# A change to a kernel

A Trainium2 kernel in raw Bass. Each change is traced through the code before it is run; then its result is given, and at the end why.

## The inputs

From the reference program:

~~~python
D_MODEL = 2048
BATCH = 1
SEQ = 256
DEPTH = 2
DEC_BATCH = 8
DEC_SEQ = 8
PAST_LEN = 2048
PAGE_SIZE = 128
N_META = 16
EPS = 1e-6
MLSTM_HEADS = 4
MLSTM_DV = D_MODEL // MLSTM_HEADS
MLSTM_DK = MLSTM_DV // 2
MLSTM_CHUNK = 64
QK_WIDTH = MLSTM_HEADS * MLSTM_DK
V_WIDTH = MLSTM_HEADS * MLSTM_DV
MLSTM_IN_WIDTH = 2 * QK_WIDTH + 2 * V_WIDTH + 2 * MLSTM_HEADS
POOL_WINDOWS = (2, 4, 8, 16)
POOL_GROUPS = len(POOL_WINDOWS)
POOL_GROUP_DIM = D_MODEL // POOL_GROUPS
POOL_PAD = max(POOL_WINDOWS) - 1
D_FF = (8 * D_MODEL // 3 + 127) // 128 * 128
CONV_WIDTH = 3
CONV_PAD = CONV_WIDTH - 1
N_MLSTM_LAYERS = (DEPTH + 1) // 2
N_POOL_LAYERS = DEPTH // 2
kernel_name = 'mlstm_pool_hybrid_decode_step'
~~~

The reference program's inputs, by name, type and shape:

~~~text
x_prompt: float32 [1, 256, 2048]
x_sample: float32 [8, 8, 2048]
state_mlstm_C: float32 [1, 8, 4, 256, 512]
state_mlstm_n: float32 [1, 8, 4, 256]
state_mlstm_m: float32 [1, 8, 4]
state_pool: float32 [1, 8, 15, 2048]
state_ffn_conv: float32 [2, 8, 2, 5504]
meta_tokens: float32 [16, 2048]
norm_mix: float32 [2, 2048]
norm_ffn: float32 [2, 2048]
norm_final: float32 [2048]
w_mlstm_in: float32 [1, 2048, 6152]
b_mlstm_gate: float32 [1, 8]
g_mlstm_out: float32 [1, 2048]
w_mlstm_out: float32 [1, 2048, 2048]
w_pool: float32 [1, 4, 512, 512]
pool_scale: float32 [1, 2048]
w_up: float32 [2, 2048, 11008]
conv_w: float32 [2, 3, 5504]
conv_b: float32 [2, 5504]
w_down: float32 [2, 5504, 2048]
~~~

## The kernel

This version passes the check below. Parts that the changes do not touch are left out, as marked.

~~~python
from contextlib import ExitStack
import concourse.bass as bass
from concourse import mybir
F32 = mybir.dt.float32
F32R = mybir.dt.float32r
ALU = mybir.AluOpType
ACT = mybir.ActivationFunctionType
P = 128
D = 2048
KT = D // P
META, SEQ = 16, 256
NP = META + SEQ
NB, NS = 8, 8
T = NP + NB * NS
# ... lines 15 to 19 left out
FT = F // P
TOK = [(0, 128), (128, 128), (256, T - 256)]
TL = TOK[2][1]
PADW = 15
CW = 512
WARM = 22
SLOTS = 4
TA = 3 * 128
TWIN = 2 * 128 + 32
STRIPS, PER = 4, 2
X0, X1, X2, XW = 0, NP, NP + NP - 128, NP + NP - 128 + 128
SPANS = [(0, P), (P - PADW, P), (2 * P - 2 * PADW, T - 2 * P + 2 * PADW)]
OUTS = [(META - 2, P), (P, 2 * P - PADW), (2 * P - PADW, T)]
# ... lines 33 to 39 stand in the diff
N_PASS = FT // PASS_T
TAIL_T = FT - N_PASS * PASS_T
C_PASS = 4 * (KT // 2) + 4 * (PASS_T // 2)
LAST_T = PASS_T + TAIL_T
C_LAST = 6 * (KT // 2) + 4 * ((LAST_T + 1) // 2)
C_POOL = C_FFN0 + (N_PASS - 1) * C_PASS + C_LAST
C_FFN1 = C_POOL + 4 * 2
HB = 2 * N_PASS + 1
ROWS = 2 * NB + 2
C_END = C_FFN1 + (N_PASS - 1) * C_PASS + C_LAST
E_HEAD = 12 + 16
# ... lines 51 to 66 left out
        self.eng, self.sem, self.base, self.n = eng, sem, 0, 0
# ... lines 68 to 79 left out
def program(nc, I, O):
    with ExitStack() as ctx:
        def sb(name, shape, dt=F32):
            return ctx.enter_context(nc.sbuf_tensor(name, shape, dt))
        def sem(name):
            return ctx.enter_context(nc.semaphore(name))
        bank = [ctx.enter_context(nc.psum_tensor(f"bank{i}", [P, 512], F32)) for i in range(8)]
        SA, SB = bank[0:4], bank[4:8]
# ... lines 88 to 90 left out
        xh = sb("xh", [P, KT, T], F32R)
        xl = sb("xl", [P, KT, T], F32R)
        w_raw = sb("w_raw", [P, SLOTS, 2, CW])
        w_hi = sb("w_hi", [P, SLOTS, 2, CW], F32R)
        w_lo = sb("w_lo", [P, SLOTS, 2, CW], F32R)
        hh = sb("hh", [P, LAST_T, T], F32R)
        hl = sb("hl", [P, LAST_T, T], F32R)
        ident = sb("ident", [P, P])
        ones = sb("ones", [P, P])
        mask = sb("mask", [P, XW])
        par = sb("par", [P, 7 * KT])
# ... lines 102 to 162 left out
        xtok = view(0, 3 * D).rearrange("p (s n) -> p s n", n=D)
# ... lines 164 to 168 left out
        spent = view(9318, D // 2)
# ... lines 170 to 182 left out
        XT = [view(at, D, n) for at, (_, n) in zip((0, 3392, 5440), SPANS)]
        psto = view(7668, D, SPANS[2][1])
        mend = view(2880, 4 * (OUTS[2][1] - OUTS[2][0])).rearrange("p (f t) -> p f t", f=4)
        band, mixer, at = [], [], 9716
        for (c0, c1), (_, n) in zip(OUTS, SPANS):
            for tables in (band, mixer):
                tables.append(view(at, 4 * (c1 - c0), n).rearrange("p (w n) -> p w n", w=4))
                at += 4 * (c1 - c0)
        past = view(at, 4 * (OUTS[2][1] - OUTS[2][0]), NB * PADW).rearrange("p (w n) -> p w n", w=4)
        pbuf = view(13000, D, NB * PADW)
        ytok = view(7668, 3 * D).rearrange("p (s n) -> p s n", n=D)
        nsto = view(5620, DK, NB * H)
        npst = view(5876, DK, H)
        sums = {k: view(14758 if k == 1 else 15670, T) for k in range(1, 5)}
        def seqs(ap, pad=0):
            return ap.rearrange("p (b s) -> p b s", s=NS + pad)[:, :, pad:]
        raw_landed = [sem(f"raw_landed{s}") for s in range(SLOTS)]
        hi_done, lo_done, chunk_used = sem("hi_done"), sem("lo_done"), sem("chunk_used")
# ... lines 201 to 209 stand in the diff
        st_sq, st_squ = sem("square_ready"), sem("square_used")
        xh_done, xl_done = sem("xh_done"), sem("xl_done")
        ssq_ready, rms_mm, rt_ready, r_ready = sem("ssq_ready"), sem("rms_mm"), sem("rt_ready"), sem("r_ready")
        wgg_ready, gates_mm = sem("wgg_ready"), sem("gates_mm")
        row_abs, row_exp, row_ln, rows_ready = sem("row_abs"), sem("row_exp"), sem("row_ln"), sem("rows_ready")
        gcol_mm, gcol_a, gcol_em = sem("gcol_mm"), sem("gcol_a"), sem("gcol_em")
        mrow_ready, mb_ready, mb_read = sem("mrow_ready"), sem("mb_ready"), sem("mb_read")
        x_exp, pm_ready, qm_ready = sem("x_exp"), sem("pm_ready"), sem("qm_ready")
        s_ready, kt_ready, ps_ready, ktok_ready = sem("s_ready"), sem("kt_ready"), sem("ps_ready"), sem("ktok_ready")
        sig_done, vt_ready, vtok_high, vtok_low = sem("sig_done"), sem("vt_ready"), sem("vtok_high"), sem("vtok_low")
# ... lines 220 to 252 left out
        def _(sp):
            def chunk(c, k, parts):
                s = k % SLOTS
                if not (isinstance(c, int) and c + k < SLOTS):
                    sp.wait_ge(lo_done, c + (k - SLOTS + 1))
                for to, src in parts:
                    sp.dma_start(to(w_raw[:, s]), src).then_inc(raw_landed[s], 16)
            def by_row(w, k0, c0, n=CW):
                return [(lambda r, j=j: r[:, j, 0:n], w[:, bass.ds(k0 + j, 1), bass.ds(c0, n)].rearrange("p a n -> p (a n)"))
                        for j in range(2)]
            def one_row(w, k0, c0):
                return [(lambda r, j=j: r[:, 0, j * 256:j * 256 + 256],
                         w[:, bass.ds(k0, 1), bass.ds(c0 + j * 256, 256)].rearrange("p a n -> p (a n)"))
                        for j in range(2)]
            def x_piece(p):
                cols = PIECES[p]
                for rows, s, src in ((slice(0, META), 0, I["meta_tokens"]), (slice(META, P), 0, I["x_prompt"][0, 0:P - META]),
                                     (slice(0, P), 1, I["x_prompt"][0, P - META:2 * P - META]),
                                     (slice(0, META), 2, I["x_prompt"][0, 2 * P - META:SEQ]),
                                     (slice(META, TL), 2, I["x_sample"].rearrange("b s d -> (b s) d"))):
                    sp.dma_start(xtok[rows, s, cols], src[:, cols]).then_inc(in_x[p], 16)
# ... lines 274 to 286 stand in the diff
            with nc.allow_non_contiguous_dma(reason="40 gate biases and stabilisers"):
                sp.dma_start(bg[0:H, :], I["b_mlstm_gate"][0, 0:H].rearrange("(h a) -> h a", a=1)).then_inc(in_gate, 16)
                sp.dma_start(bg[32:32 + H, :], I["b_mlstm_gate"][0, H:2 * H].rearrange("(h a) -> h a", a=1)).then_inc(in_gate, 16)
                sp.dma_start(row[11][0:H, 0:NB], I["state_mlstm_m"][0].rearrange("b h -> h b")).then_inc(in_gate, 16)
            sp.dma_start(mb[:, :, :].rearrange("p b h -> p (b h)"),
                         I["state_mlstm_m"].rearrange("a b h -> a (b h)").to_broadcast([P, NB * H])).then_inc(in_gate, 16)
            qk_chunk(0, 0, 6)
            for i in range(2):
                sp.dma_start(ctok[:, 2 * i, :], I["conv_w"][i, 0:2].rearrange("j (k p) -> (j k) p", p=P)).then_inc(in_tab, 16)
                sp.dma_start(ctok[0:FT, 2 * i + 1, :], I["conv_w"][i, 2].rearrange("(k p) -> k p", p=P)).then_inc(in_tab, 16)
                sp.dma_start(ctok[FT:2 * FT, 2 * i + 1, :],
                             I["conv_b"][i].rearrange("(k p) -> k p", p=P)).then_inc(in_tab, 16)
            sp.dma_start(ntok, I["state_mlstm_n"][0].rearrange("b h k -> (b h) k")).then_inc(in_tab, 16)
            qk_chunk(0, 0, 7)
# ... lines 301 to 309 left out
            def head(h, c):
                if not isinstance(h, int):
                    for k in range(KT // 2):
                        qk_chunk(c, h, k)
# ... lines 314 to 350 left out
            def down(i, c, j, kd):
                k0 = 0
                for n in range(4):
                    if n == 0 and i == 0 and kd > PASS_T:
# ... lines 355 to 357 left out
                        sp.dma_start(psto, I["norm_mix"][1:2, :].to_broadcast([SPANS[2][1], D])).then_inc(in_gain, 16)
# ... lines 359 to 394 left out
                    sp.dma_start(to[:, q * 512:(q + 1) * 512], ytok[0:n, s, q * 512:(q + 1) * 512]).then_inc(stored, 16)
            sp.wait_ge(stored, 16 * (2 + 2 + 12))
            for b in range(NB):
                sp.wait_ge(c_stored[b], H * 16)
            sp.wait_ge(cst_stored, 16 * H)
            sp.wait_ge(tail_stored[0], 2 * 32 * (N_PASS + 1))
            sp.wait_ge(tail_stored[1], 2 * 32 * N_PASS)
        @block.tensor
        def _(pe):
            def split_products(out, kt, s, j, m, xhk, xlk, first, last):
                wh, wl = w_hi[:, s, j, m:m + P], w_lo[:, s, j, m:m + P]
# ... lines 406 to 413 stand in the diff
                    pe.wait_ge(lo_done, c + (k0 + i + 1))
                    if fresh:
                        fresh(2 * i)
                    for t in range(nt):
                        if i == 0 and free:
                            free(t)
                        if i == 0 and guard and t in guard:
                            pe.wait_ge(*guard[t])
                        for j in range(min(2, nkt - 2 * i)):
                            kt = 2 * i + j
                            mm_ = split_products(banks[t][:, c0:T], kt, s, j, t * P, xhi[:, kt, c0:T], xlo[:, kt, c0:T],
                                                 kt == 0, kt == nkt - 1)
                        if i == (nkt + 1) // 2 - 1 and t < nt - 1:
                            mm_.then_inc(acc_done, 1)
                    mm_.then_inc(chunk_used, 1)
            def after(e):
                return lambda t: pe.wait_ge(evac, e + (t + 1))
            def turned(n):
                if n % 3 < 2:
                    pe.wait_ge(st_ev, 2 + 2 * (n // 3) + n % 3)
# ... lines 434 to 450 stand in the diff
                turned(11)
                pe.wait_ge(wgg_ready, 1)
                for k in range(KT // 4):
                    for s in range(4):
                        kt = 4 * k + s
                        m_ = pe.matmul(SB[3][32 * s:32 * s + 32, 0:T], wgg[:, kt, :], x[:, kt, :], start=(k == 0),
                                       stop=(k == KT // 4 - 1), skip_group_check=True)
                m_.then_inc(gates_mm, 1)
            def row_scales():
                pe.wait_ge(rdiag_ready, 1)
                for s, (t0, n) in enumerate(TOK):
                    m_ = pe.matmul(SB[0][:, t0:t0 + n], ones[0:n, :], rdiag[0:n, s, 0:n], start=True, stop=True)
# ... lines 463 to 465 left out
            def parameters():
                pe.wait_ge(in_tab, 16 * 7)
                for i in range(2):
                    for s in range(2):
                        at = (2 * i + s) * 2 * FT
                        m_ = pe.transpose(SB[2][:, at:at + 2 * FT], ctok[:, 2 * i + s, :], ident[0:2 * FT, 0:2 * FT])
                m_.then_inc(st_tr, 1)
                for k in range(2):
                    m_ = pe.transpose(SB[3][:, k * 32:(k + 1) * 32], ntok[:, k * P:(k + 1) * P], ident[0:32, 0:32])
                m_.then_inc(st_tr, 1)
            pe.wait_ge(consts, 1)
            for _ in range(WARM):
# ... lines 478 to 483 stand in the diff
                pe.matmul(out, ones[:, :], sums[k], start=True, stop=True).then_inc(rms_mm, 1)
            def new_states(h, e):
                def products(r):
                    i, k = r // 2, r % 2
                    if r == 0:
                        pe.wait_ge(evac, e)
                        pe.wait_ge(wkb_ready, h + 1)
                    else:
                        pe.wait_ge(c_updated, 16 * h + 4 * r)
                    ks = slice(k * P, (k + 1) * P)
                    for n, (wk, vt) in enumerate(((wkb_h, vtok_h), (wkb_h, vtok_l), (wkb_l, vtok_h))):
                        for s in range(STRIPS):
                            own = slice(32 * s, 32 * s + 32)
# ... lines 497 to 499 left out
                return {at: (lambda r=r: products(r)) for r, at in enumerate((1, 2, 4, 5))}
            def head(h, c, e):
                first = h == 0
                def columns():
                    pe.wait_ge(rows_ready, 1)
                    pe.wait_ge(evac, e + 4)
                    for s in range(3):
                        cols = slice(s * P, s * P + P) if s < 2 else slice(0, P)
                        at = s * 8
                        pe.transpose(SA[1][:, at:at + 4], row[8][0:H, cols] if s < 2 else rpad[0], ident[0:H, 0:H])
                        m_ = pe.transpose(SA[1][:, at + 4:at + 8], mtrow[:, cols] if s < 2 else rpad[1], ident[0:H, 0:H])
                    m_.then_inc(gcol_mm, 1)
                    stabilisers(SA[3])
                def stabilisers(out):
                    pe.wait_ge(mrow_ready, h + 1)
                    pe.matmul(out[:, 0:T], ones[32:32 + H, :], mm[:, :], start=True, stop=True).then_inc(mb_ready, 1)
                def next_stabilisers():
# ... lines 517 to 523 stand in the diff
                else:
                    gemm(SA, c, 0, KT, 4, xh, xl, 0, free=after(e - 8), amid={**new_states(h - 1, e), 7: next_stabilisers})
                    guard = {t: (c_updated, 16 * h) for t in range(3)}
                    guard[3] = (mb_read, h + 1)
                def scores():
                    if first:
                        pe.wait_ge(gcol_a, 1)
                        pe.wait_ge(mb_read, 1)
                    pe.wait_ge(evac, e + 4)
                    for s, (out, t0, t1) in enumerate(((SA[0][:, X0:X1], 0, NP), (SA[0][:, X1:X2], P, NP),
                                                       (SA[3][:, 0:P], 2 * P, TA))):
                        for k in range(2):
                            m_ = pe.matmul(out, qk[:, 2 + k, s * P:(s + 1) * P], qk[:, k, t0:t1],
                                           start=(k == 0), stop=(k == 1))
                    m_.then_inc(s_ready, 1)
                    for k in range(2):
                        for s in range(3):
                            m_ = pe.transpose(SA[1 + k][:, s * P:(s + 1) * P], qk[:, 2 + k, s * P:(s + 1) * P], ident[:, :])
                    m_.then_inc(kt_ready, 1)
                def values():
                    pe.wait_ge(evac, e + 8)
                    for f in range(4):
                        for s in range(3):
                            m_ = pe.transpose(SB[f][:, s * P:(s + 1) * P], v[:, f, s * P:(s + 1) * P], ident[:, :])
# ... lines 548 to 584 left out
                def hidden():
                    pe.wait_ge(n_read, h + 1)
                    pe.wait_ge(hn_ready, 3 * h + 3)
                    for s, (t0, n) in enumerate(((0, P), (P, P), (2 * P, P))):
                        for f in range(4):
                            m_ = pe.transpose(SB[f][:, t0:t0 + n], hn[:, s, f * P:(f + 1) * P], ident[:, :])
                    m_.then_inc(ht_ready, 1)
                gemm(SB, c, 8, KT, 4, xh, xl, 0, free=None if first else after(e - 4), guard=guard,
                     amid={2: columns, 5: scores} if first else {2: scores})
                gemm(SA, c, 16, KT, 4, xh, xl, 0,
                     guard={0: (ps_ready, h + 1), 1: (ktok_ready, h + 1)},
                     amid={1: values, 3: own_numerators, 4: past_numerators, 7: hidden})
                pe.wait_ge(wkp_ready, h + 1)
                for k in range(2):
                    pe.wait_ge(evac, e + (8 + (3, 4)[k]))
                    for s in range(2):
                        ks = slice(k * P, (k + 1) * P)
                        weighted(SA[2 + k][:, :], wkp_h[:, s, ks], wkp_l[:, s, ks], s, s == 0, False)
                for n, (wk, vt) in enumerate(((wkp_h, vtok_h), (wkp_h, vtok_l), (wkp_l, vtok_h))):
                    for k in range(2):
                        tail = slice(32 * k, 32 * k + META)
# ... lines 606 to 608 left out
                guard = {2: (cst_ready, 2 * h + 1), 3: (cst_ready, 2 * h + 2)}
                for n in range(4):
                    gemm((SA, SB)[n % 2], c, 24 + 2 * n, 4, 4, hh, hl, 0,
                         free=after(e + 4 + 4 * n) if n >= 2 else None, guard=guard if n == 0 else None,
                         fresh=(lambda kt: pe.wait_ge(hl_ready, 4 * h + (kt + 2))) if n == 0 else None)
            def up(i, c, e, j, nq, nt):
                first = j == 0
                fresh = (lambda kt: pe.wait_ge(xl_done, (1 + i) * KT + kt + 2)) if first else None
                eb = 0
                k0 = 0
                for q in range(nq):
                    hj = i * HB + 2 * j + q
                    def history():
# ... lines 622 to 626 left out
                        pe.transpose(SB[2][:, 0:n], hb[0:n, :], ident[0:n, 0:n]).then_inc(hist_mm, 1)
                    amid = {} if q else {4: history}
                    if first and q == 0 and i == 0:
                        amid = {**new_states(H - 1, e), 7: history}
                    gemm(SA, c, k0, KT, nt, xh, xl, G0[i],
                         free=after(e + (eb - 8)), fresh=fresh if q == 0 else None,
                         guard={2: (tail_read, hj)} if q == 1 or j == N_PASS else None, amid=amid)
# ... lines 634 to 637 left out
                    guard = {} if q else {2: (hist_read, hj + 1)}
                    if first and q == 0:
                        guard[3] = (rt_ready, (2, 4)[i])
                    gemm(SB, c, k0, KT, nt, xh, xl, A0[i], free=after(e + (eb - 4)), guard=guard,
                         amid={4: lambda: tails(q, nt, hj + 1)})
                    k0 += KT // 2
                    eb += 2 * nt
            def down(i, c, e, j, n_q, nt, hj, amid_last=None):
                k0 = 0
                for n in range(4):
                    if n == 0:
                        free = lambda t: pe.wait_ge(evac, e - nt)
                    elif n == 1:
                        free = lambda t: pe.wait_ge(evac, e)
                    else:
                        free = after(e + (4 * n - 8))
                    gemm((SA, SB)[n % 2], c, k0, n_q, 4, hh, hl, A0[i], free=free, guard={2: (tail_read, hj)} if n == 0 else None,
                         fresh=(lambda kt: pe.wait_ge(hl_ready, 4 * H + i * FT + 8 * j + min(kt + 2, n_q))) if n == 0 else None,
                         amid={1: amid_last} if n == 3 and amid_last else None)
                    k0 += (n_q + 1) // 2
            def tails(q, nt, n):
                pe.wait_ge(last_ready, n)
                pe.transpose(SA[2][0:nt * ROWS, 0:P], last[:, q, 0:nt * ROWS], ident[:, :]).then_inc(tail_mm, 1)
            def turn(i):
                n, (c0, m) = i // 3, SPANS[i % 3]
# ... lines 663 to 669 left out
                for t in range(4):
                    m_ = pe.transpose(turn_bank[i][0:m, t * P:(t + 1) * P], x[:, 4 * n + t, c0:c0 + m], ident[:, :])
# ... lines 672 to 675 left out
            def pooling():
# ... lines 677 to 681 left out
                for s, (c0, m) in enumerate(SPANS):
                    out, cols, one = SB[3][0:m, s:s + 1], slice(c0, c0 + m), ones[:, 0:1]
                    pe.matmul(out, squares[2][:, 2, cols], one, start=True, stop=False)
                    used = pe.matmul(out, squares[2][:, 3, cols], one, start=False, stop=False)
                    m_ = pe.matmul(out, sums[2][:, cols], one, start=False, stop=True)
# ... lines 687 to 690 left out
                def mix(g):
# ... lines 692 to 697 left out
                    for t in range(4):
# ... lines 699 to 704 left out
                        ks = slice(kt * P, (kt + 1) * P)
# ... lines 706 to 710 left out
                def project(g):
                    free = [lambda t: pe.wait_ge(xt_read[(7 + t) % 2], (7 + t) // 2 + 1), lambda t: pe.wait_ge(pd_low, 13 + t),
                            after(E_POOL), after(E_POOL + 4)][g]
                    gemm((SA, SB)[g % 2], C_POOL, 2 * g, 4, 4, xh[:, 4 * g:4 * g + 4], xl[:, 4 * g:4 * g + 4], G0[1],
                         free=free, fresh=lambda kt: pe.wait_ge(pd_low, 4 * g + kt + 2))
# ... lines 716 to 719 left out
            def normalisers():
                pe.wait_ge(evac, E_END - 4)
                for k in range(2):
                    m_ = pe.transpose(SA[0][0:NB * H, k * P:(k + 1) * P], nT[:, k].rearrange("p b h -> p (b h)"), ident[:, :])
                m_.then_inc(no_mm, 1)
                for k in range(2):
                    m_ = pe.transpose(SA[1][0:H, k * P:(k + 1) * P], nP[:, k], ident[:, :])
# ... lines 727 to 740 left out
            for q in range(4):
                if q == 2:
# ... lines 743 to 745 left out
                    for s in range(3):
                        n = NB * NS if s == 2 else P
                        out, cols, one = SB[3][0:n, s:s + 1], slice(META + s * P, META + s * P + n), ones[:, 0:1]
                        pe.matmul(out, squares[4][:, 2, cols], one, start=True, stop=False)
                        pe.matmul(out, squares[4][:, 3, cols], one, start=False, stop=False)
                        m_ = pe.matmul(out, sums[4][:, cols], one, start=False, stop=True)
                    m_.then_inc(rms_mm, 1)
                for t in range(4):
                    kt = 4 * q + t
                    pe.wait_ge(y_ready, kt + 1)
                    for s in range(3):
# ... lines 757 to 767 left out
                        m_ = pe.transpose(YB[i % 8][0:n, t * P:(t + 1) * P], x[:, kt, META + s * P:META + s * P + n], ident[:, :])
# ... lines 769 to 771 left out
        def _(act):
            def hi(c, k):
# ... lines 774 to 777 left out
                if not (isinstance(c, int) and c + k < SLOTS):
                    act.wait_ge(chunk_used, c + (k - SLOTS + 1))
                nc.scalar.activation(w_hi[:, s], w_raw[:, s], ACT.Copy).then_inc(hi_done, 1)
# ... lines 781 to 783 left out
            def turned(i):
# ... lines 785 to 789 left out
                nc.scalar.activation(XT[s][:, n * CW:(n + 1) * CW], turn_bank[i][0:SPANS[s][1], :], ACT.Copy).then_inc(xt_read[0], 1)
            def hand_over(stage, n):
# ... lines 792 to 794 left out
                for kt in range(4 * n, 4 * n + 4):
                    act.wait_ge(evac, e + kt + 1)
                    if stage in (1, 3):
                        c0 = G0[stage // 2]
                        nc.scalar.activation(xh[:, kt, c0:], x[:, kt, c0:], ACT.Copy,
                                             scale=par[:, gain + kt:gain + kt + 1]).then_inc(xh_done, 1)
# ... lines 801 to 804 left out
                for kt in range(4 * n, 4 * n + 4):
                    g = par[:, gain + kt:gain + kt + 1]
                    if stage == 4 and n < 3:
                        act.wait_ge(st_sq, sq + kt + 1)
                        nc.scalar.activation(x[:, kt, META:], x[:, kt, META:], ACT.Copy, scale=g).then_inc(y_ready, 1)
            def first_squares(k0, k1):
                for kt in range(k0, k1):
                    if kt > 3:
                        act.wait_ge(st_squ, kt - 3)
                    nc.scalar.activation(squares[1][:, kt % 4], x[:, kt], ACT.Square).then_inc(st_sq, 1)
            def rms(ps, k):
                act.wait_ge(rms_mm, k)
                nc.scalar.activation(sums[k], ps[:, 0:T], ACT.Sqrt, bias=eps[:, :], scale=1.0 / D).then_inc(rt_ready, 1)
# ... lines 818 to 835 stand in the diff
                    nc.scalar.activation(spent[0:n, 0:cols.stop - cols.start], xtok[0:n, s, cols], ACT.Square,
                                         accum_out=parts[0:n, s, p:p + 1]).then_inc(row_sq, 1)
            at = 0
            for a in (I["norm_mix"], I["norm_ffn"], I["norm_final"].rearrange("(a n) -> a n", a=1), I["g_mlstm_out"],
                      I["pool_scale"]):
                n = a.shape[0] * KT
# ... lines 842 to 847 stand in the diff
            hi(0, 2)
            gather(1)
            x_high(1)
            hi(0, 3)
            gather(2)
            x_high(2)
            hi(0, 4)
            act.wait_ge(consts, 2)
            row_squares(0)
            hi(0, 5)
            row_squares(1)
            gather(3)
# ... lines 860 to 863 left out
            nc.scalar.activation(rtok[:, 1], rtok[:, 0], ACT.Sqrt, bias=eps[:, :], scale=1.0 / D).then_inc(rt_ready, 1)
            act.wait_ge(gates_mm, 1)
            nc.scalar.activation(gsum, SB[3][:, 0:T], ACT.Copy).then_inc(gates_read, 1)
# ... lines 867 to 878 left out
            def head(h, c, e):
# ... lines 880 to 885 left out
                else:
                    his(c, 10, 12)
                    act.wait_ge(gcol_a, 1)
                    nc.scalar.activation(gcol[:, :, 1], gcol[:, :, 1], ACT.Exp, scale=-1.0).then_inc(gcol_em, 1)
# ... lines 890 to 895 left out
                for k in range(2):
                    m_ = nc.scalar.activation(ktok[:, :, k * P:(k + 1) * P],
                                              SA[1 + k][:, 0:TA].rearrange("p (s n) -> p s n", n=P), ACT.Copy)
# ... lines 899 to 901 left out
                nc.scalar.activation(PS_h, PS, ACT.Copy).then_inc(ps_high, 1)
                his(c, 16, 20)
                for f in range(4):
                    act.wait_ge(vt_ready, 4 * h + f + 1)
                    nc.scalar.activation(vtok_h[:, :, f * P:(f + 1) * P],
                                         SB[f][:, 0:TA].rearrange("p (s n) -> p s n", n=P), ACT.Copy).then_inc(vtok_high, 1)
# ... lines 908 to 916 left out
                nc.scalar.activation(stat[:, 5], stat[:, 4], ACT.Sqrt, bias=eps[:, :], scale=1.0 / DV).then_inc(z_sqrt, 1)
# ... lines 918 to 920 left out
                nc.scalar.activation(wkp_h[:, 0], ktok[:, 0], ACT.Copy, scale=X[:, X1 - 1:X1])
                nc.scalar.activation(wkp_h[:, 1], ktok[:, 1], ACT.Copy, scale=X[:, X2 - 1:X2])
                nc.scalar.activation(wkp_h[:, 2], ktok[:, 2], ACT.Copy, scale=wtail[:, :]).then_inc(wkp_high, 1)
# ... lines 924 to 927 left out
                for f in range(4):
                    act.wait_ge(hf_ready, 4 * h + f + 1)
                    nc.scalar.activation(hh[:, f], hf[:, f], ACT.Copy).then_inc(hh_ready, 1)
# ... lines 931 to 933 left out
                for k in range(2):
                    nc.scalar.activation(Cst[:, k], SA[2 + k][:, :], ACT.Copy).then_inc(cst_ready, 1)
                act.wait_ge(wsum_ready, 2 * h + 2)
                act.wait_ge(wkp_ready, h + 1)
                for i in range(PER):
                    m_ = nc.scalar.activation(wkb_h[:, i], ktok[:, 2], ACT.Copy, scale=wsum[:, 4 + i:5 + i])
# ... lines 940 to 948 left out
            def up(i, c, e, j, nq, nt, h0=0):
# ... lines 950 to 952 left out
                for q in range(nq):
# ... lines 954 to 964 left out
                    if q == 0:
                        act.wait_ge(hist_mm, i * (N_PASS + 1) + j + 1)
                        if nq > 1:
                            if not (i == 0 and first):
                                act.wait_ge(hist_read, hj)
                            nc.scalar.activation(hist, SB[2][:, nt * 2 * NB:nq * nt * 2 * NB], ACT.Copy).then_inc(hist_kept, 1)
# ... lines 971 to 978 left out
                    nc.scalar.activation(E[:, 0:nt, 2 + NP:].rearrange("p f (b s) -> p f b s", s=NS + 2)[:, :, :, 0:2],
                                         past.rearrange("p (f b s) -> p f b s", b=NB, s=2),
                                         ACT.Copy).then_inc(hist_read, 1)
# ... lines 982 to 984 left out
                    for t in range(nt):
                        act.wait_ge(evac, e + (eb + t + 1))
                        nc.scalar.activation(Tt[:, t, a0:GW - 2], E[:, t, a0 + 2:GW], ACT.Identity,
                                             bias=cp[:, 3, 4 * q + t:4 * q + t + 1],
                                             scale=cp[:, 2, 4 * q + t:4 * q + t + 1]).then_inc(tap0_ready, 1)
# ... lines 990 to 996 left out
                    for t in range(nt):
                        act.wait_ge(evac, e + (eb + nt + t + 1))
                        nc.scalar.activation(hh[:, h0 + 4 * q + t, a0:], fh[:, t, a0:], ACT.Copy).then_inc(hh_ready, 1)
# ... lines 1000 to 1004 left out
            def last_down(i, c, k0):
                nd = (LAST_T + 1) // 2
                for n in range(4):
# ... lines 1008 to 1020 left out
                    if i == 1 and n == 2:
                        act.wait_ge(no_mm, 2)
                        nc.scalar.activation(nsto, SA[0][0:NB * H, 0:DK], ACT.Copy).then_inc(no_read, 1)
                        nc.scalar.activation(npst, SA[1][0:H, 0:DK], ACT.Copy).then_inc(no_read, 1)
# ... lines 1025 to 1031 left out
            def tails(i, j, q, nt, n):
# ... lines 1033 to 1037 left out
                nc.scalar.activation(tst[0:nt * ROWS, q], SA[2][0:nt * ROWS, 0:P], ACT.Copy).then_inc(tail_read, 1)
                act.wait_ge(tail_read, n)
                cols = bass.ds((j * 8 + 4 * q) * P, nt * P)
                act.dma_start(O["conv_prompt"][i, 0][:, cols].rearrange("r (t p) -> r t p", p=P),
                              tst[0:2 * nt, q]).then_inc(tail_stored[q], 16)
                act.dma_start(O["conv_sample"][i].rearrange("b r f -> (b r) f")[:, cols].rearrange("r (t p) -> r t p", p=P),
                              tst[2 * nt:ROWS * nt, q]).then_inc(tail_stored[q], 16)
            def pooling():
# ... lines 1046 to 1048 left out
                nc.scalar.activation(stat[:, 5, 0:2], SB[3][:, 0:2], ACT.Sqrt, bias=eps[:, :], scale=1.0 / D)
                nc.scalar.activation(stat[0:n, 5, 2:3], SB[3][0:n, 2:3], ACT.Sqrt, bias=eps[0:n, :],
                                     scale=1.0 / D).then_inc(rt_ready, 1)
                act.wait_ge(r_ready, 3)
                act.wait_ge(tables_ready, 1)
                nc.scalar.activation(mixer[1], band[1], ACT.Copy, scale=stat[:, 6, 1:2]).then_inc(mixer_a, 1)
# ... lines 1055 to 1057 left out
                def past_end(kt):
                    act.wait_ge(mixed, kt + 1)
                    nc.scalar.activation(mend[:, kt % 4], SB[kt % 4][:, T:2 * T - a], ACT.Copy).then_inc(mend_past, 1)
                def high(g):
                    for t in range(4):
# ... lines 1063 to 1066 left out
                        nc.scalar.activation(xh[:, kt, G0[1]:a], SB[t][:, G0[1]:a], ACT.Copy, scale=par[:, KT + kt:KT + kt + 1])
                        nc.scalar.activation(xh[:, kt, a:], mend[:, t], ACT.Copy).then_inc(xh_done, 1)
# ... lines 1069 to 1087 left out
            nc.scalar.activation(stat[:, 5, 0:2], SB[3][:, 0:2], ACT.Sqrt, bias=eps[:, :], scale=1.0 / D).then_inc(rt_ready, 1)
            nc.scalar.activation(stat[0:64, 5, 2:3], SB[3][0:64, 2:3], ACT.Sqrt, bias=eps[0:64, :], scale=1.0 / D).then_inc(rt_ready, 1)
            act.wait_ge(pool_stored, 48)
            act.wait_ge(r_ready, 5)
            for i in range(0, 12, 2):
# ... lines 1093 to 1095 left out
                nc.scalar.activation(ytok[0:n, s, q * 512:(q + 1) * 512], YB[i % 8][0:n, :], ACT.Copy,
                                     scale=stat[0:n, 6, s:s + 1]).then_inc(y_read[0], 1)
        @block.vector
        def _(dve):
            step = Chain(dve, dve_step)
            V = nc.vector
            def lo(c, k):
                s = k % SLOTS
                if isinstance(c, int) and c + k >= C_END:
                    return
                dve.wait_ge(hi_done, c + (k + 1))
                V.tensor_tensor(w_lo[:, s], w_raw[:, s], w_hi[:, s].bitcast(F32), ALU.subtract).then_inc(lo_done, 1)
            def los(c, k0, k1):
                for k in range(k0, k1):
                    lo(c, k)
            def x_low(stage, gain, c0, k0, k1):
                for kt in range(k0, k1):
                    dve.wait_ge(xh_done, stage * KT + kt + 1)
                    V.scalar_tensor_tensor(xl[:, kt, c0:], x[:, kt, c0:], par[:, gain * KT + kt:gain * KT + kt + 1],
                                           xh[:, kt, c0:].bitcast(F32), ALU.mult, ALU.subtract).then_inc(xl_done, 1)
            def inv_rms(k):
                dve.wait_ge(rt_ready, k)
                V.reciprocal(rbc[:, :], sums[k - 1]).then_inc(r_ready, 1)
                dve.wait_ge(r_ready, k)
            def summed(t, nt, a, c):
                if t < nt - 1:
                    dve.wait_ge(acc_done, a + (t + 1))
                else:
                    dve.wait_ge(chunk_used, c)
            def add_to_x(banks, n, c0, a, c):
                for t in range(4):
# ... lines 1127 to 1145 stand in the diff
            x_low(0, 0, 0, 8, 12)
            lo(0, 4)
            lo(0, 5)
            dve.wait_ge(in_gate, 16 * 5)
            dve.wait_ge(consts, 2)
            dve.wait_ge(st_ev, 1)
            V.tensor_tensor(wgg[:, :, 0:8], wgr, par[:, 0:KT].unsqueeze(2).to_broadcast([P, KT, 8]), ALU.mult).then_inc(wgg_ready, 1)
            gather(3)
            x_low(0, 0, 0, 12, 16)
            dve.wait_ge(row_sq, 9)
            step(V.tensor_tensor(rtok[:, 2], parts[:, :, 0], parts[:, :, 1], ALU.add))
            V.tensor_tensor(rtok[:, 0], rtok[:, 2], parts[:, :, 2], ALU.add).then_inc(row_sum, 1)
            lo(0, 6)
            dve.wait_ge(rt_ready, 1)
            step(V.reciprocal(rtok[:, 2], rtok[:, 1]))
            for s in range(3):
                m_ = V.tensor_scalar(rdiag[:, s], ident[:, :], rtok[:, 2, s:s + 1], None, ALU.mult)
            m_.then_inc(rdiag_ready, 1)
            lo(0, 7)
# ... lines 1165 to 1168 left out
            h4 = slice(0, H)
# ... lines 1170 to 1173 left out
            lo(0, 8)
            dve.wait_ge(st_tr, 14)
            V.tensor_copy(cpar[:, :].rearrange("p i a f -> p (i a f)"), SB[2][:, 0:8 * FT]).then_inc(st_ev, 1)
            dve.wait_ge(st_tr, 15)
            V.tensor_copy(nT[:, :, :, :].rearrange("p k b h -> p (k b h)"), SB[3][:, 0:64]).then_inc(st_ev, 1)
            lo(0, 9)
# ... lines 1180 to 1193 left out
            def head(h, c, e, a):
# ... lines 1195 to 1217 left out
                lo(c, 11)
                if first:
                    dve.wait_ge(gcol_mm, 1)
                    V.tensor_copy(gcol[:, :].rearrange("p s a h -> p (s a h)"), SA[1][:, 0:24]).then_inc(gcol_a, 1)
                    lo(c, 12)
# ... lines 1223 to 1266 left out
                lo(c, 19)
                for f in range(4):
                    dve.wait_ge(vtok_high, 4 * h + f + 1)
                    cols = slice(f * P, (f + 1) * P)
                    V.tensor_tensor(vtok_l[:, :, cols], SB[f][:, 0:TA].rearrange("p (s n) -> p s n", n=P),
                                    vtok_h[:, :, cols].bitcast(F32), ALU.subtract).then_inc(vtok_low, 1)
# ... lines 1273 to 1280 left out
                lo(c, 23)
# ... lines 1282 to 1299 left out
                for s, scale in enumerate((X[:, X1 - 1:X1], X[:, X2 - 1:X2], wtail[:, :])):
                    m_ = V.scalar_tensor_tensor(wkp_l[:, s], ktok[:, s], scale, wkp_h[:, s].bitcast(F32), ALU.mult, ALU.subtract)
# ... lines 1302 to 1323 left out
                lo(c, 27)
                for n in range(4):
                    lo(c, 28 + 2 * n)
                    add_to_x((SA, SB)[n % 2], n, 0, a + (9 + 3 * n), c + (26 + 2 * n))
                    lo(c, 29 + 2 * n)
                    if isinstance(h, int) and h == H - 1:
                        x_low(1, 2, G0[0], 4 * n, 4 * n + 4)
            def scales(h, nM):
# ... lines 1332 to 1334 left out
                step(V.tensor_copy(gh[:, :], par[:, bass.ds(5 * KT + 4 * h, 4)]))
# ... lines 1336 to 1351 left out
            def up(i, c, e, j, nq, nt, a, h0=0):
# ... lines 1353 to 1356 left out
                for q in range(nq):
# ... lines 1358 to 1372 left out
                    lo(c, k0 + 11)
# ... lines 1374 to 1401 left out
            def down(i, c, a):
                nd = PASS_T // 2
                for n in range(4):
# ... lines 1405 to 1407 left out
                    lo(c, k0 + 3 + nd)
            def last_down(i, c, a):
                nd = (LAST_T + 1) // 2
                for n in range(4):
# ... lines 1412 to 1419 left out
                    if i == 1 and n == 3:
                        for kt in range(12, KT):
                            dve.wait_ge(st_sq, 3 * KT + kt + 1)
                            V.tensor_scalar(x[:, kt, META:], x[:, kt, META:], par[:, 4 * KT + kt:4 * KT + kt + 1], None,
                                            ALU.mult).then_inc(y_ready, 1)
                    if not (i == 0 and n == 3):
                        lo(c, k0 + 3 + nd)
# ... lines 1427 to 1440 left out
            def pooling():
                for i in (3, 5):
                    turned(i)
                lo(C_POOL, 2)
# ... lines 1445 to 1453 left out
                def end(kt):
                    t = kt % 4
                    dve.wait_ge(mend_past, kt + 1)
                    V.scalar_tensor_tensor(mend[:, t], SB[t][:, a:T], par[:, KT + kt:KT + kt + 1], mend[:, t],
                                           ALU.mult, ALU.add).then_inc(mend_ready, 1)
                def low(kt):
                    t = kt % 4
                    dve.wait_ge(xh_done, 2 * KT + kt + 1)
                    V.scalar_tensor_tensor(xl[:, kt, G0[1]:a], SB[t][:, G0[1]:a], par[:, KT + kt:KT + kt + 1],
                                           xh[:, kt, G0[1]:a].bitcast(F32), ALU.mult, ALU.subtract)
                    V.tensor_tensor(xl[:, kt, a:], mend[:, t], xh[:, kt, a:].bitcast(F32), ALU.subtract).then_inc(pd_low, 1)
# ... lines 1465 to 1468 left out
                def out(g):
                    for t in range(4):
                        summed(t, 4, A_POOL + 3 * g, C_POOL + 2 * g + 2)
                        f = 4 * g + t
                        V.scalar_tensor_tensor(x[:, f, G0[1]:], (SA, SB)[g % 2][t][:, G0[1]:T], par[:, 6 * KT + f:6 * KT + f + 1],
                                               x[:, f, G0[1]:], ALU.mult, ALU.add).then_inc(evac, 1)
                lo(C_POOL, 3)
# ... lines 1476 to 1480 left out
                for g in range(4):
                    lo(C_POOL, 4 + 2 * g)
                    out(g)
                    lo(C_POOL, 5 + 2 * g)
                    if g == 0:
                        rows()
                    if g < 3:
                        x_low(3, 3, G0[1], 4 * g, 4 * g + 4)
                x_low(3, 3, G0[1], 12, 16)
# ... lines 1490 to 1519 left out
        def _(pool):
# ... lines 1521 to 1523 left out
            step(G.memset(ident[:, :], 0.0))
            G.affine_select(out=ident[:, :], in_=ident[:, :], compare_op=ALU.not_equal, fill=1.0, base=0,
# ... lines 1526 to 1536 left out
            for s in range(4):
                own = slice(32 * s, 32 * s + 2 * H)
                G.tensor_copy(pick[own, 0:H], ident[own, 32 * s:32 * s + H])
                G.tensor_copy(pick[own, 32:32 + H], ident[own, 32 * s + H:32 * s + 2 * H])
# ... lines 1541 to 1612 left out
            def pool_tables():
                own = OUTS[2][1] - NP
                for i, w in enumerate(WINDOWS):
# ... lines 1616 to 1673 left out
OUTPUTS = [("y_prompt", (1, SEQ, D)), ("y_sample", (NB, NS, D)), ("C_prompt", (1, 1, H, DK, DV)), ("n_prompt", (1, 1, H, DK)),
           ("m_prompt", (1, 1, H)), ("pool_prompt", (1, 1, PADW, D)), ("conv_prompt", (2, 1, 2, F)),
           ("C_sample", (1, NB, H, DK, DV)), ("n_sample", (1, NB, H, DK)), ("m_sample", (1, NB, H)),
           ("pool_sample", (1, NB, PADW, D)), ("conv_sample", (2, NB, 2, F))]
# ... lines 1678 to 1682 left out
    arrays, I, O = {}, {}, {}
# ... lines 1684 to 1686 left out
        I[name] = nc.dram_tensor(f"in_{name}", a.shape, mybir.dt.from_np(a.dtype), kind="ExternalInput").ap()
# ... lines 1688 to 1692 left out
~~~

## The check

Each version is built for the chip and then run in the instruction-level simulator with its race detector on. The run must end, and the outputs must be finite and agree with the reference within bounds. A version can fail by a data race, a semaphore race, a deadlock, NaN or inf, wrong values, a read of memory that it has not written, or a refusal by the build. The simulator fills memory that was never written with NaN and refuses most reads of bytes that still belong to an earlier tile. The race detector takes semaphore waits and drains, with what follows from them, as order. Queue order serves between TensorE's matmuls and transposes, except in the row-tile case below; on another engine it does not order a compute instruction's write after an earlier compute instruction's read, whatever the distance. It also counts as data races, when nothing orders them, two engines on one PSUM bank and 32-partition quadrant, reads included; two matmuls from different row tiles of one tiling mode into one bank and quadrant; and two Pool instructions in which different Q7 cores both read or both write the same 16 partitions, the cores being counted from each operand's start partition. A wait on an engine's compute instruction covers its earlier compute instructions. Most reads of SBUF or PSUM bytes last written under another tensor's name are refused, padding included.

## Change 1, to the kernel above

~~~diff
--- before.py
+++ after.py
@@ -33,7 +33,8 @@
 WINDOWS = (2, 4, 8, 16)
 GW = 2 + NP + NB * (2 + NS)
 BIG = -1.0e38
-PIECES = (slice(0, D // 4), slice(D // 4, D // 2), slice(D // 2, D))
+HALF = 2 * P
+PIECES = (slice(0, HALF), slice(HALF, 2 * HALF), slice(D // 4, D // 2), slice(D // 2, 3 * D // 4), slice(3 * D // 4, D))
 C_HEAD = 3 * (KT // 2) + 4 * 2
 C_FFN0 = H * C_HEAD
 PASS_T = 8
@@ -201,9 +202,10 @@
         evac, acc_done = sem("accumulator_read"), sem("accumulator_done")
         dve_step, pool_step = sem("dve_step"), sem("pool_step")
         in_par, in_gate = sem("in_par"), sem("in_gate")
-        in_x = [sem(f"in_x{s}") for s in range(3)]
+        in_x = [sem(f"in_x{s}") for s in range(5)]
         consts, warmed = sem("consts"), sem("warmed")
         pe_passed, pool_passed = sem("pe_passed"), sem("pool_passed")
+        half_tr, half_ev, half_eva = sem("half_transposed"), sem("half_read_vector"), sem("half_read_scalar")
         st_tr, st_ev, st_eva = sem("start_transposed"), sem("start_read_vector"), sem("start_read_scalar")
         in_tab, row_sq, row_sum, rdiag_ready = sem("in_tables"), sem("rows_squared"), sem("rows_summed"), sem("rdiag_ready")
         rbc_mm, gates_read, gates_sum = sem("rbc_mm"), sem("gates_read"), sem("gates_sum")
@@ -274,13 +276,10 @@
             def qk_chunk(c, h, k):
                 chunk(c, k, [(lambda r, j=j: r[:, :, j * DK:(j + 1) * DK],
                               w_in[:, 2 * k:2 * k + 2, bass.ds(j * QK_W + h * DK, DK)]) for j in range(2)])
-            x_piece(0)
-            qk_chunk(0, 0, 0)
-            qk_chunk(0, 0, 1)
-            x_piece(1)
-            qk_chunk(0, 0, 2)
-            qk_chunk(0, 0, 3)
-            x_piece(2)
+            for p in range(4):
+                x_piece(p)
+                qk_chunk(0, 0, p)
+            x_piece(4)
             qk_chunk(0, 0, 4)
             qk_chunk(0, 0, 5)
             sp.dma_start(wgr, w_in[:, :, 2 * QK_W + 2 * V_W:]).then_inc(in_gate, 16)
@@ -406,8 +405,21 @@
                 pe.matmul(out, wh, xhk, start=first, stop=False)
                 pe.matmul(out, wh, xlk, start=False, stop=False)
                 return pe.matmul(out, wl, xhk, start=False, stop=last)
-            def gemm(banks, c, k0, nkt, nt, xhi, xlo, c0, free=None, guard=None, fresh=None, amid=None):
-                for i in range((nkt + 1) // 2):
+            def first_chunk(banks, c):
+                pe.wait_ge(lo_done, c + 1)
+                pe.wait_ge(xh_done, 2)
+                for t in range(4):
+                    for w in (w_hi, w_lo):
+                        for j in range(2):
+                            pe.matmul(banks[t][:, 0:T], w[:, 0, j, t * P:t * P + P], xh[:, j, :],
+                                      start=w is w_hi and j == 0, stop=False)
+                pe.wait_ge(xl_done, 2)
+                for t in range(4):
+                    for j in range(2):
+                        mm_ = pe.matmul(banks[t][:, 0:T], w_hi[:, 0, j, t * P:t * P + P], xl[:, j, :], start=False, stop=False)
+                mm_.then_inc(chunk_used, 1)
+            def gemm(banks, c, k0, nkt, nt, xhi, xlo, c0, free=None, guard=None, fresh=None, amid=None, done=0):
+                for i in range(done, (nkt + 1) // 2):
                     if amid and i in amid:
                         amid[i]()
                     s = (k0 + i) % SLOTS
@@ -434,17 +446,23 @@
                 else:
                     pe.wait_ge(st_eva, n // 3 + 1)
             def to_features(q):
-                pe.wait_ge(in_x[min(q, 2)], 16 * 5)
+                pe.wait_ge(in_x[q + 1], 16 * 5)
                 for s, (t0, m) in enumerate(TOK):
                     n = 3 * q + s
                     if n == 3:
                         pe.wait_ge(st_ev, 1)
                     elif n > 3:
                         turned(n - 4)
-                    for t in range(4):
+                    for t in range(2 if q == 0 else 0, 4):
                         kt = 4 * q + t
                         m_ = pe.transpose(SB[n % 4][:, t * P:t * P + m], xtok[0:m, s, kt * P:(kt + 1) * P], ident[0:m, 0:m])
                     m_.then_inc(st_tr, 1)
+            def first_half():
+                pe.wait_ge(in_x[0], 16 * 5)
+                for s, (t0, m) in enumerate(TOK):
+                    for t in range(2):
+                        m_ = pe.transpose(SA[s][:, t * P:t * P + m], xtok[0:m, s, t * P:(t + 1) * P], ident[0:m, 0:m])
+                    m_.then_inc(half_tr, 1)
             def gates():
                 turned(9)
                 turned(10)
@@ -478,6 +496,7 @@
                 pe.transpose(SA[0][:, 0:P], ident[:, :], ident[:, :])
             pe.wait_ge(in_par, 16 * 5)
             pe.transpose(SB[3][:, 0:7 * KT], ptok, ident[0:7 * KT, 0:7 * KT]).then_inc(st_tr, 1)
+            first_half()
             to_features(0)
             def sum_squares(out, k):
                 pe.wait_ge(ssq_ready, k)
@@ -517,7 +536,8 @@
                     pe.wait_ge(c_updated, 16 * h)
                     stabilisers(SB[3])
                 if first:
-                    gemm(SA, c, 0, KT, 4, xh, xl, 0, fresh=lambda kt: pe.wait_ge(xl_done, kt + 2),
+                    first_chunk(SA, c)
+                    gemm(SA, c, 0, KT, 4, xh, xl, 0, done=1, fresh=lambda kt: pe.wait_ge(xl_done, kt + 2),
                          amid={1: lambda: to_features(1), 2: lambda: to_features(2), 4: lambda: to_features(3), 5: gates,
                                6: row_scales, 7: parameters})
                     guard = {0: (r_ready, 1), 1: (row_abs, 1), 2: (st_ev, 10), 3: (st_ev, 11)}
@@ -818,18 +838,30 @@
             def sqrt_table():
                 nc.scalar.activation(warm[:, :], eps[:, :], ACT.Sqrt).then_inc(warmed, 1)
             def gather(q):
+                f = 2 if q == 0 else 0
                 act.wait_ge(st_tr, 1 + 3 * q + 3)
-                nc.scalar.activation(x[:, 4 * q:4 * q + 4, TOK[2][0]:T],
-                                     SB[(3 * q + 2) % 4][:, :].rearrange("p (f t) -> p f t", t=P)[:, :, 0:TL],
+                nc.scalar.activation(x[:, 4 * q + f:4 * q + 4, TOK[2][0]:T],
+                                     SB[(3 * q + 2) % 4][:, :].rearrange("p (f t) -> p f t", t=P)[:, f:, 0:TL],
                                      ACT.Copy).then_inc(st_eva, 1)
+            def gather_half():
+                act.wait_ge(half_tr, 3)
+                nc.scalar.activation(x[:, 0:2, TOK[2][0]:T], SA[2][:, 0:HALF].rearrange("p (f t) -> p f t", t=P)[:, :, 0:TL],
+                                     ACT.Copy).then_inc(half_eva, 1)
+            def x_high_half():
+                act.wait_ge(st_ev, 1)
+                act.wait_ge(half_ev, 2)
+                act.wait_ge(half_eva, 1)
+                for kt in range(2):
+                    nc.scalar.activation(xh[:, kt], x[:, kt], ACT.Copy, scale=par[:, kt:kt + 1]).then_inc(xh_done, 1)
             def x_high(q):
                 act.wait_ge(st_ev, 3 + 2 * q)
                 act.wait_ge(st_eva, q + 1)
-                for kt in range(4 * q, 4 * q + 4):
+                for kt in range(4 * q + (2 if q == 0 else 0), 4 * q + 4):
                     nc.scalar.activation(xh[:, kt], x[:, kt], ACT.Copy, scale=par[:, kt:kt + 1]).then_inc(xh_done, 1)
             def row_squares(p):
-                act.wait_ge(in_x[p], 16 * 5)
-                cols = PIECES[p]
+                cols = (slice(0, D // 4), slice(D // 4, D // 2), slice(D // 2, D))[p]
+                for q in ((0, 1), (2,), (3, 4))[p]:
+                    act.wait_ge(in_x[q], 16 * 5)
                 for s, (t0, n) in enumerate(TOK):
                     if p + s:
                         act.wait_ge(row_sq, 3 * p + s)
@@ -842,6 +874,8 @@
                 act.dma_start(ptok[at:at + n, :], a.rearrange("a (k p) -> (a k) p", p=P)).then_inc(in_par, 16)
                 at += n
             hi(0, 0)
+            gather_half()
+            x_high_half()
             gather(0)
             x_high(0)
             hi(0, 1)
@@ -1127,19 +1161,25 @@
                     summed(t, 4, a, c)
                     V.tensor_tensor(x[:, 4 * n + t, c0:], banks[t][:, c0:T], x[:, 4 * n + t, c0:], ALU.add).then_inc(evac, 1)
             def gather(q):
+                f = 2 if q == 0 else 0
                 for s in range(2):
                     dve.wait_ge(st_tr, 1 + 3 * q + s + 1)
-                    V.tensor_copy(x[:, 4 * q:4 * q + 4, s * P:s * P + P],
-                                  SB[(3 * q + s) % 4][:, :].rearrange("p (f t) -> p f t", t=P)).then_inc(st_ev, 1)
+                    V.tensor_copy(x[:, 4 * q + f:4 * q + 4, s * P:s * P + P],
+                                  SB[(3 * q + s) % 4][:, :].rearrange("p (f t) -> p f t", t=P)[:, f:]).then_inc(st_ev, 1)
+            def gather_half():
+                for s in range(2):
+                    dve.wait_ge(half_tr, s + 1)
+                    V.tensor_copy(x[:, 0:2, s * P:s * P + P],
+                                  SA[s][:, 0:HALF].rearrange("p (f t) -> p f t", t=P)).then_inc(half_ev, 1)
             dve.wait_ge(st_tr, 1)
             V.tensor_copy(par[:, :], SB[3][:, 0:7 * KT]).then_inc(st_ev, 1)
+            gather_half()
+            lo(0, 0)
             gather(0)
-            lo(0, 0)
-            x_low(0, 0, 0, 0, 2)
+            x_low(0, 0, 0, 0, 4)
             lo(0, 1)
-            x_low(0, 0, 0, 2, 4)
+            gather(1)
             lo(0, 2)
-            gather(1)
             x_low(0, 0, 0, 4, 8)
             gather(2)
             lo(0, 3)
~~~

### Trace

1. The diff, hunk by hunk.
- `HALF` = 256. `PIECES` becomes columns 0:256, 256:512, 512:1024, 1024:1536, 1536:2048.
- Five `in_x` semaphores; new `half_tr`, `half_ev`, `half_eva`.
- SP issues piece p before chunk p, then piece 4.
- PE: `first_chunk` on SA[0..3]; `gemm` gains `done`.
- PE: `to_features(q)` waits on `in_x[q+1]` and starts at t=2 for q=0; `first_half` transposes kt 0,1 into SA[0..2].
- PE: calls to `first_half()` and to `first_chunk` followed by `gemm(done=1)`.
- ACT: `gather_half`, `x_high_half`, a narrowed `gather(0)` and `x_high(0)`, new `row_squares` waits, and their calls.
- DVE: `gather_half`, a narrowed `gather(0)`, reordered `lo`, `gather`, `x_low`.

2. Do the pieces match their readers? Each `x_piece` issues five DMAs on its own semaphore, total 80 = `16 * 5`. `first_half` reads columns 0:256 after `in_x[0]`. `to_features(0)` reads kt 2,3, columns 256:512, after `in_x[1]`. q=1 reads 512:1024 after `in_x[2]`, q=2 reads 1024:1536 after `in_x[3]`, q=3 reads 1536:2048 after `in_x[4]`. `row_squares` waits on (0,1) for 0:512, (2) for 512:1024, (3,4) for 1024:2048. Every read has the full count of its own piece ahead of it.

3. Can SP stall before a piece that PE needs? Chunks 0 to 3 take no wait (`c + k < SLOTS`). Piece 4 goes out before chunk 4, whose wait is `lo_done` ≥ 1. All pieces are issued unconditionally.

4. Are the new PSUM reads of written bytes only? T = 336, TL = 80. `first_half` writes SA[0] and SA[1] columns 0:256, and SA[2] columns 0:80 and 128:208. DVE reads `SA[s][:, 0:HALF]` after `half_tr` ≥ s+1. ACT reads `[:, :, 0:TL]` of SA[2], exactly 0:80 and 128:208, after `half_tr` ≥ 3. `to_features(0)` writes SB[0], SB[1] at 256:512 and SB[2] at 256:336, 384:464; both `gather(0)` slice `[:, f:]` with f = 2, matching. Operands are fp32, PSUM to SBUF, shapes [128,2,128] and [128,2,80] on both sides: legal for DVE and ACT.

5. Do two engines meet on a bank? PE writes SA[0] (after the warm-up transposes, same queue), increments `half_tr`, and moves to SA[1]. DVE reads SA[0] while PE writes SA[1] or SA[2]; ACT reads SA[2] only after the last transpose. PE then writes SB[0..2]. The Trainium skill, PSUM — Partial Sum Buffer, says different banks run clean and matmuls complete in program order. No bank is shared in this window.

6. Does `first_chunk` overwrite SA[0..2] under the gathers? Its waits before the first matmul are `lo_done` ≥ 1 and `xh_done` ≥ 2. The two `xh_done` increments come from `x_high_half`, which first waits `half_ev` ≥ 2 and `half_eva` ≥ 1. Those fire on completion of the DVE reads of SA[0], SA[1] and the ACT read of SA[2]. `pe.wait_ge(xh_done, 2)` therefore orders all three reads before the first matmul.

7. Are the other operands of `first_chunk` ready? `lo(0, 0)` waits `hi_done` ≥ 1 and increments `lo_done`, covering `w_hi[:, 0]` and `w_lo[:, 0]`. `xh[:, 0:2]` is covered by `xh_done` ≥ 2, and its scale `par` by `act.wait_ge(st_ev, 1)`. `xl[:, 0:2]` follows `xl_done` ≥ 2 from `x_low(0, 0, 0, 0, 4)`, kt in order. That `x_low` reads x for kt 0,1 after `xh_done` ≥ kt+1, hence after both half gathers; for kt 2,3 after `x_high(0)`, which waits `st_ev` ≥ 3 and `st_eva` ≥ 1. Ordered through waits throughout.

8. Is the accumulation the same? Per bank t: wh·xh for j=0 (start), j=1, then wl·xh twice, later wh·xl twice: the three products of `split_products` for kt 0,1. Each bank gets one start, on its first matmul, and each group has its own bank. That start clears the bits the transposes set, so columns 0:336 are overwritten, then added to. `gemm` resumes at i=1: kt = 2, `kt == 0` false, slot 1, `lo_done` ≥ 2. `stop` falls on kt = 15. Interleaved transposes go to SB banks only. The sum is unchanged apart from order.

9. What went with the skipped trip i=0? The `lo_done` ≥ 1 wait, `fresh(0)` (`xl_done` ≥ 2) and one `chunk_used` increment; `first_chunk` holds all three. This call passes no `free` or `guard`, and `amid` has no key 0. `acc_done` increments belong to i=7. `chunk_used` = 1 sits on the last matmul of slot 0, and `hi(0, 4)` waits for that value before rewriting `w_hi[:, 0]`; `lo(0, 4)` follows `hi_done` ≥ 5. Slot 0 is released at the right point.

10. Do the old counters shift? `st_tr`: par 1, then three per `to_features`, 13 in all, then 14, 15. `st_ev`: par 1, `gather(0)` 2,3, `gather(1)` 4,5; the half gathers use their own semaphores. `st_eva` is one per `gather`. `xh_done` gets 2 + 2 for q=0, so kt still maps to kt+1. Each semaphore keeps one producer engine in the printed lines, and these counters are raised by compute instructions alone, so no wait on them is ambiguous.

11. Is there a wait cycle? PE before `first_chunk` needs only DMAs and `consts`. ACT: `hi(0,0)`, `gather_half` (`half_tr` 3), `x_high_half` (DVE par copy and `gather_half`, both first on DVE), `gather(0)` (`st_tr` 4), `x_high(0)` (`st_ev` 3). DVE: `lo(0,0)` needs `hi(0,0)`, the first ACT step; `gather(0)` needs `st_tr` 2,3; `x_low` 0:4 needs `xh_done` 4, given by `x_high(0)`. `first_chunk` then finishes. `lo(0,1)` needs `hi(0,1)`, next on ACT.

12. `gather(1)` now stands before `lo(0, 2)` on DVE. It needs `st_tr` 5,6 from `to_features(1)`, which runs at the head of i=1, before the `lo_done` ≥ 2 wait. Its waits on `st_ev`: n=3 `st_ev` ≥ 1; n=4 `turned(0)`, `st_ev` ≥ 2; n=5 `turned(1)`, `st_ev` ≥ 3; all from `gather(0)` or earlier. At i=2, `to_features(2)` needs `st_eva` 1, `st_ev` 4 and 5 from `gather(1)`; then `lo_done` ≥ 3 from `lo(0,2)`, which needs `hi(0,2)`, placed before ACT's `gather(1)`. `fresh(4)` needs `xl_done` ≥ 6 from `x_low` 4:8, after `x_high(1)` (`st_ev` 5, `st_eva` 2 via `st_tr` 7). Every wait resolves from earlier work.

13. Bank reuse in SB: n=4 writes all of SB[0] after `st_ev` ≥ 2, n=5 SB[1] after ≥ 3, n=6 SB[2] after `st_eva` ≥ 1. The readers of q=0 are finished each time. On DVE, the moved neighbours write disjoint parts of x, xl and `w_lo`; slots 1 and 2 are first writes.

14. Resources: three semaphores plus two more `in_x`, five in all; the full count lies partly in omitted lines and cannot be formed. No new SBUF tensor. `row_squares` keeps p = 0..2, so `row_sq` still ends at 9 and `spent` still holds 1024 columns. Any other use of `PIECES` or `in_x` in omitted lines cannot be checked.

15. No fault was found in the printed lines. The riskiest new access is the first matmul of `first_chunk` onto SA[0..2], just read by DVE and ACT; `pe.wait_ge(xh_done, 2)`, behind the `half_ev` and `half_eva` waits of `x_high_half`, closes it. The version is expected to pass.

Verdict before the run: it passes the check (chance of passing: 88 in 100).

### Result

The version passed the check. It also gave the right result on a Trainium2 chip.

## Why change 1 passed

A near version failed with a data race:

~~~text
PsumBankConflict: PSUM bank conflict (core 0): PE WRITE(bank4) and the earlier DVE READ(bank4) both use PSUM bank 4, partitions 0-31, and nothing orders them: the earlier instruction is DVE instruction #2 and engine PE is only synchronized with DVE instructions through #0.
Prior Instruction I-23954 : DVE TensorCopy wait:S[half_transposed]>=1 out=[dt.float32@x_set:[[5376, 128], [336, 2], [1, 128]]] in=[dt.float32@bank4_set:[[512, 128], [1, 256]]]  update:S[half_read_vector]++1
[cut]
~~~

From that version to this one:

~~~diff
--- before.py
+++ after.py
@@ -462,5 +462,5 @@
                 for s, (t0, m) in enumerate(TOK):
                     for t in range(2):
-                        m_ = pe.transpose(SB[s][:, t * P:t * P + m], xtok[0:m, s, t * P:(t + 1) * P], ident[0:m, 0:m])
+                        m_ = pe.transpose(SA[s][:, t * P:t * P + m], xtok[0:m, s, t * P:(t + 1) * P], ident[0:m, 0:m])
                     m_.then_inc(half_tr, 1)
             def gates():
@@ -846,5 +846,5 @@
             def gather_half():
                 act.wait_ge(half_tr, 3)
-                nc.scalar.activation(x[:, 0:2, TOK[2][0]:T], SB[2][:, 0:HALF].rearrange("p (f t) -> p f t", t=P)[:, :, 0:TL],
+                nc.scalar.activation(x[:, 0:2, TOK[2][0]:T], SA[2][:, 0:HALF].rearrange("p (f t) -> p f t", t=P)[:, :, 0:TL],
                                      ACT.Copy).then_inc(half_eva, 1)
             def x_high_half():
@@ -1171,5 +1171,5 @@
                     dve.wait_ge(half_tr, s + 1)
                     V.tensor_copy(x[:, 0:2, s * P:s * P + P],
-                                  SB[s][:, 0:HALF].rearrange("p (f t) -> p f t", t=P)).then_inc(half_ev, 1)
+                                  SA[s][:, 0:HALF].rearrange("p (f t) -> p f t", t=P)).then_inc(half_ev, 1)
             dve.wait_ge(st_tr, 1)
             V.tensor_copy(par[:, :], SB[3][:, 0:7 * KT]).then_inc(st_ev, 1)
~~~

The weak place is the PSUM bank that takes the new half transposes. PE runs `first_half()` and then `to_features(0)` with no wait on a reader between them: n = 0, 1, 2 take neither `pe.wait_ge(st_ev, 1)` nor `turned`. In the near version both wrote `SB[0..2]`. bank4 is `SB[0]`; the message names the DVE copy that waits on `half_transposed` and reads 256 columns of it. The PE write is not printed; it is likely the first transpose of `to_features(0)`, into columns 256:384. The columns are disjoint, but the check counts two engines on one bank and quadrant as a race, and the Trainium skill, PSUM — Partial Sum Buffer, states that such accesses collide on the chip even at different columns. Message and page agree.

This version writes `SA[s][:, t * P:t * P + m]` and both `gather_half` read `SA`, so `to_features(0)` writes banks that neither gather reads. The next writer of `SA[0..2]` is `first_chunk`, held by `pe.wait_ge(xh_done, 2)`; `x_high_half` raises `xh_done` only after `half_ev` ≥ 2 and `half_eva` ≥ 1. The chip run gave the right result; the near version on the chip: not run.

The trace in hindsight. The forecast was right. Steps 5 and 6 decided it: step 5 placed the half transposes in `SA[0..2]` and `to_features(0)` in `SB[0..2]`, the separation the near version lacked, and step 6 closed the reuse by `first_chunk` with `xh_done` ≥ 2. Step 11 is false in "`hi(0,0)`, the first ACT step": five `act.dma_start(ptok...)` loads precede it on that queue. Step 11 also says PE before `first_chunk` needs "only DMAs and `consts`"; the end of `row_scales` and other parts of that queue are left out, so this rested on the printed part. The last sentence of step 10 holds for the counters listed there, not for every semaphore: in the printed lines both ACT and DVE increment `y_ready`. Step 14 rested on left-out lines; the pass settles the semaphore total and any other use of `PIECES` or `in_x`.

To carry over. When a transpose stage is split so that an early part is evacuated while PE goes on, list the bank of every PE write that follows without a wait and check that no gather is reading that bank, whatever the columns. Then find the wait that holds the next writer of the borrowed banks.
